# A change to a kernel

A Trainium2 kernel in Tile for eight cores. Each change is traced through the code before it is run; then its result is given, and at the end why.

## The inputs

From the reference program:

~~~python
D_MODEL = 1024
BATCH = 1
SEQ = 512
DEPTH = 2
GRID_W = 64
CTX_LEN = 256
N_MOD = 9
D_FF = 2816
MACARON = 0.5
A_HEADS = 8
QK_NOPE = 64
QK_ROPE = 32
V_DIM = 64
Q_RANK = 384
KV_RANK = 256
A_WIDTH = A_HEADS * V_DIM
ATTN_SCALE = 1.0 / math.sqrt(QK_NOPE + QK_ROPE)
ROPE_BASE = 10000.0
Q_BLOCK = 128
CHUNK = 128
B_GROUPS = 4
B_GROUP_CH = 128
B_WIDTH = B_GROUPS * B_GROUP_CH
OFF_KV = Q_RANK
OFF_KR = Q_RANK + KV_RANK
OFF_B = OFF_KR + QK_ROPE
IN_E = OFF_B + 2 * B_WIDTH
CONV_W = 31
LN_EPS = 1e-5
RMS_EPS = 1e-6
ALPHA = (2 * DEPTH) ** 0.25
BETA = (8 * DEPTH) ** -0.25
N_EVEN = (DEPTH + 1) // 2
N_ODD = DEPTH // 2
kernel_name = "hybrid_mla_gmlp_conformer_dit"
_first_inputs = setup_float32
_narrow_inputs = setup_float32
~~~

The reference program's inputs, by name, type and shape, before any split over the cores:

~~~text
x: bfloat16 [1, 512, 1024]
c: bfloat16 [1, 1024]
ctx: bfloat16 [1, 256, 1024]
c_ctx: bfloat16 [1024]
w_mod: bfloat16 [2, 1024, 9216]
b_mod: bfloat16 [2, 9216]
ln_g: bfloat16 [2, 3, 1024]
ln_b: bfloat16 [2, 3, 1024]
ffn_w13: bfloat16 [2, 2, 1024, 5632]
ffn_w2: bfloat16 [2, 2, 2816, 1024]
e_w_in: bfloat16 [1, 1024, 1696]
e_q_norm: bfloat16 [1, 384]
e_kv_norm: bfloat16 [1, 256]
e_w_q_up: bfloat16 [1, 384, 768]
e_w_kv_up: bfloat16 [1, 256, 1024]
e_sgu_g: bfloat16 [1, 512]
e_sgu_b: bfloat16 [1, 512]
e_w_s: bfloat16 [1, 4, 128, 128]
e_b_s: bfloat16 [1, 4, 128]
e_w_out: bfloat16 [1, 1024, 1024]
o_w_pw1: bfloat16 [1, 1024, 2048]
o_b_pw1: bfloat16 [1, 2048]
o_w_dw: bfloat16 [1, 31, 1024]
o_b_dw: bfloat16 [1, 1024]
o_ln_g: bfloat16 [1, 1024]
o_ln_b: bfloat16 [1, 1024]
o_w_out: bfloat16 [1, 1024, 1024]
o_b_out: bfloat16 [1, 1024]
~~~

## The kernel

This version passes the check below. Parts that the changes do not touch are left out, as marked.

~~~python
import math
import ml_dtypes
import numpy as np
import concourse.bass as bass
from concourse import mybir
BF = mybir.dt.bfloat16
F32 = mybir.dt.float32
F16 = mybir.dt.float16
I32 = mybir.dt.int32
ACT = mybir.ActivationFunctionType
ALU = mybir.AluOpType
AX = mybir.AxisListType
# ... lines 13 to 15 left out
SCALE = 1.0 / math.sqrt(96.0)
# ... lines 17 to 54 left out
def _build(tc, nc, pool, psum, ins, out):
    V, S, T, P = nc.vector, nc.scalar, nc.tensor, nc.gpsimd
    def sb(shape, dt, name, tag=None, bufs=1):
        return pool.tile(shape, dt, name=name, tag=tag or name, bufs=bufs)
    def ps(shape, dt, tag, name=None):
        return psum.tile(shape, dt, name=name or tag, tag=tag, bufs={"gu": 2, "y": 3, "m": 3}[tag])
    def coll(out_ap, in_ap, stream, **kw):
        with tc.collective(replica_groups=G8, shared_outs=[out_ap], sems=1, stream=stream) as cc:
            (r,) = cc.sems
            inc = cc.remote_dma_broadcast_einops(out_ap, in_ap, remote_sem=r, **kw)
            cc.wait_inc(r, inc, acquire=[out_ap])
# ... lines 66 to 72 left out
    def mark(name, ins_):
        ev[name] = ins_.ins
    def load(dst, src, after=None):
# ... lines 76 to 95 left out
    def load_x(b, after=None):
# ... lines 97 to 100 left out
    ones1k = sb([128, 128], BF, "ones1k")
    V.memset(ones1k[:], 1.0 / 1024)
    ones_f = sb([128, 128], F32, "ones_f")
    V.memset(ones_f[:], 1.0)
    warm = sb([128, 1], F32, "warm")
# ... lines 106 to 119 left out
    def alloc_w13(l, f):
        w13[l, f] = sb([128, 8, 2, 352], BF, f"w13_{l}{f}", tag="w13", bufs=2)
    def load_w13(l, f, h, after, us=(0, 1)):
        for u in us:
            load(w13[l, f][:, 4 * h:4 * h + 4, u, :],
                 ins["ffn_w13"][l, f, 512 * h:512 * h + 512, bass.ds(pid * 352 + u * 2816, 352)].rearrange("(k p) c -> p k c", p=128),
                 after)
    def load_w2(l, f, after):
        t = sb([128, 3, 1024], BF, f"w2_{l}{f}", tag="w2", bufs=2)
        load(t[:, 0:2, :], ins["ffn_w2"][l, f, 0:256, :].rearrange("(c p) d -> p c d", p=128), after)
        load(t[0:96, 2, :], ins["ffn_w2"][l, f, 256:352, :], after)
        w2[l, f] = t
    def warm_up(n, tag):
        p = ps([128, 4, 128], F32, tag)
        for _ in range(n):
# ... lines 135 to 188 left out
    def x_modulate(b, pp):
        h = sb([128, 8, 256], F16, f"h0_{b}", tag=f"hx{b}", bufs=1)
        w = 1 if b == 2 else 0
        for k in range(4):
            V.tensor_scalar(h[:, k, :], pp[0][:, k, :], sc1[:, k, w:w + 1], mods[0, 0][:, k, w:w + 1],
                            op0=ALU.mult, op1=ALU.add)
            S.activation(h[:, 4 + k, :], pp[1][:, k, :], ACT.Identity, bias=mods[0, 0][:, 4 + k, w:w + 1],
                         scale=sc1[:, 4 + k, w:w + 1])
# ... lines 197 to 212 left out
    w_in = sb([128, 8, 1696], BF, "w_in", tag="wbig")
# ... lines 214 to 236 left out
    PT = None
# ... lines 238 to 243 left out
    def ffn(b, hk, l, f, gates, hooks={}):
# ... lines 245 to 251 left out
        for c in range(3):
            m = ms[c]
            gu = ps([128, 2, 256], F32, "gu")
            gus = [gu[:, 0, :], gu[:, 1, :]]
            if c != 1:
                gus[1] = ps([128, 256], F32, "m")[:]
            for ks in ((range(4), range(4, 8)) if c == 0 else (range(8),)):
                for u in range(2):
                    for k in ks:
                        T.matmul(gus[u][0:m], lhsT=wg[:, k, u, c * 128:c * 128 + m], rhs=hk(k),
# ... lines 262 to 268 left out
            if c == 0:
                mark(f"sg{l}{f}{b}", a)
# ... lines 271 to 275 left out
        def mm(bank, n, fe, j, cs):
            if bank not in ys:
                ys[bank] = ps([128, n, 256], F32, {3: "gu", 4: "m"}.get(bank, "y"), "ys")
            for c in cs:
                T.matmul(ys[bank][:, j, :], lhsT=wd[0:ms[c], c, fe * 128:(fe + 1) * 128],
                         rhs=hid[0:ms[c], c, :], start=(c == 0), stop=(c == 2))
        def evac(bank, fe, j, on_act):
            o = send[fe // 4][:, :, fe % 4, :]
            s_ = ys[bank][:, j, :].rearrange("p (s i) -> p s i", s=8)
            if on_act:
                mark(f"ev{l}{f}{b}", S.activation(o, s_, ACT.Identity, scale=gt()[:, fe:fe + 1]))
            else:
                mark(f"ev{l}{f}{b}+", V.tensor_scalar(o, s_, gt()[:, fe:fe + 1], None, op0=ALU.mult))
        recv = [sb([128, 8, 4, 32], F16, f"recv{b}{q}", tag=f"recv{b}{q}") for q in range(2)]
        def exchange(q):
            coll(recv[q][:], send[q][:], f"s{b}{q}", rearrange="R p S k i -> S p R k i")
# ... lines 292 to 310 left out
    def keep_busy(n):
        p = ps([128, 4, 128], F32, "m")
        for _ in range(n):
            T.matmul(p[:], lhsT=ident[:], rhs=ident[:].unsqueeze(1).to_broadcast([128, 4, 128]), start=True, stop=True)
    def square(z, n, key, zz=None, ks=(slice(0, 8),)):
        if zz is None:
            zz = sb([128, 8, 2, n], F16, "zz" + key, tag=f"zz{n}", bufs=2)[:]
        for k in ks:
            S.activation(zz[:, k, 1, :], z[:, k, :], ACT.Square, scale=1.0 / 32)
            V.tensor_copy(zz[:, k, 0, :], z[:, k, :])
        return zz
    HALF = (slice(0, 4), slice(4, 8))
    def square_half(hf, z, q):
        if q == 0:
            zzs[hf] = sb([128, 8, 2, 32], F16, "zz", tag="zz32", bufs=2)[:]
        square(z, 32, "", zzs[hf], (HALF[q],))
    def mid(ap, n):
        return ap.unsqueeze(1).to_broadcast([128, 8, n])
    def rsqrt(v, shape, key, fill=()):
        w = sb([*shape[:1], 4, *shape[1:]], F32, "rw" + key, tag="rw" + key, bufs=2)
        y, g, m = (w[:, i] for i in range(3))
        fill = list(fill)
        V.tensor_scalar(y.bitcast(I32), v.bitcast(I32), -0.5, 1597463007.0, op0=ALU.mult, op1=ALU.add)
        if fill:
            fill.pop(0)()
        V.scalar_tensor_tensor(g, v, 0.5, y, op0=ALU.mult, op1=ALU.mult)
        if fill:
            fill.pop(0)()
        V.tensor_tensor(m, g, y, op=ALU.mult)
        if fill:
            fill.pop(0)()
        V.scalar_tensor_tensor(y, m, -1.5, y, op0=ALU.add, op1=ALU.mult)
        V.scalar_tensor_tensor(g, m, -1.5, g, op0=ALU.add, op1=ALU.mult)
        V.tensor_tensor(m, g, y, op=ALU.mult)
        V.scalar_tensor_tensor(y, m, -1.5, y, op0=ALU.add, op1=ALU.mult)
        return y
# ... lines 347 to 350 left out
    RC = (2.18895399, -2.19052002, 1.31417755, -0.312612339)
    def rsqrt_gen(v, y, g, m):
        V.tensor_scalar(y.bitcast(I32), v.bitcast(I32), -0.5, 1597463007.0, op0=ALU.mult, op1=ALU.add)
        yield
        V.tensor_tensor(g, v, y, op=ALU.mult)
        yield "A"
        V.tensor_tensor(m, g, y, op=ALU.mult)
        yield
        V.scalar_tensor_tensor(g, m, RC[2] / RC[3], m, op0=ALU.add, op1=ALU.mult)
        yield
        V.scalar_tensor_tensor(g, g, RC[1] / RC[3], m, op0=ALU.add, op1=ALU.mult)
        yield
        V.scalar_tensor_tensor(y, g, RC[0] / RC[3], y, op0=ALU.add, op1=ALU.mult)
        yield "B"
    def mean_stats(zz, n):
        st = ps([128, 2, n], F32, "m")
        for k in range(8):
            T.matmul(st[:], lhsT=ones1k[:], rhs=zz[:, k, :, :], start=(k == 0), stop=(k == 7))
        return st
    def ln_gen(zz, z, n, A, B, dst, cb=None, late=None, scaled_late=False):
# ... lines 371 to 376 left out
        yield
        def center(h):
            k = slice(4 * h, 4 * h + 4)
            V.tensor_tensor(x[:, k, :], z[:, k, :], st[:, 0, :].unsqueeze(1).to_broadcast([128, 4, n]), op=ALU.subtract)
        def scaled(h):
            k = slice(4 * h, 4 * h + 4)
            V.tensor_tensor(t[:, k, :], x[:, k, :], A[:, k].unsqueeze(2).to_broadcast([128, 4, n]), op=ALU.mult)
        V.tensor_copy(ms[:, 0, :], st[:, 0, :])
        yield
        center(0)
        yield
        V.scalar_tensor_tensor(ms[:, 1, :], ms[:, 0, :], -1.0, ms[:, 0, :], op0=ALU.mult, op1=ALU.mult)
        yield
        center(1)
        yield
        V.scalar_tensor_tensor(ms[:, 2, :], st[:, 1, :], 1024.0, ms[:, 1, :], op0=ALU.mult, op1=ALU.add)
        yield
        scaled(0)
        yield
        V.tensor_scalar(ms[:, 2, :], ms[:, 2, :], 1e-5, 1e-5, op0=ALU.add, op1=ALU.max)
        yield
        scaled(1)
        yield
        yield from rsqrt_gen(ms[:, 2, :], y, g, m)
        for q in range(2):
            k = slice(4 * q, 4 * q + 4)
            V.scalar_tensor_tensor(t[:, k, :], t[:, k, :], RC[3], y.unsqueeze(1).to_broadcast([128, 4, n]),
                                   op0=ALU.mult, op1=ALU.mult)
            yield
        for q in range(2):
            k = slice(4 * q, 4 * q + 4)
            V.tensor_tensor(dst[:, k, :], t[:, k, :], B[:, k].unsqueeze(2).to_broadcast([128, 4, n]), op=ALU.add)
            if cb:
                cb(q)
            if q == 0:
                yield
        if late:
            def go():
                A2, B2, dst2, cb2 = late
                if scaled_late:
                    P.tensor_tensor(x[:], x[:], bc(A2, n), op=ALU.mult)
                    P.tensor_tensor(x[:], x[:], mid(y, n), op=ALU.mult)
                    P.tensor_tensor(dst2, x[:], bc(B2, n), op=ALU.add)
# ... lines 420 to 423 left out
                V.scalar_tensor_tensor(t2[:], t2[:], RC[3], mid(y, n), op0=ALU.mult, op1=ALU.mult)
# ... lines 425 to 427 left out
        yield
    def run(gen, upto=None):
        for mark_ in gen:
            if upto is not None and mark_ == upto:
                return
    def step(gen, n):
        for _ in range(n):
            next(gen, None)
    def merge(a, b):
        for _ in a:
            next(b, None)
        run(b)
    hk = [None] * 3
    def allgather_h(b, h):
        r = sb([128, 2, 8, 4, 32], F16, f"hh{b}", tag=f"hx{b}", bufs=1)
        hk[b] = lambda k: r[:, k // 4, :, k % 4, :]
        def go(q):
            coll(r[:, q], h[:, 4 * q:4 * q + 4, :], (f"s{b}", f"s{b}0")[q], repeat="R p k i -> S p R k i")
        return go
    def coef(l, i, l2, j, w):
        g = PT[:, (l * 3 + i) * 8:(l * 3 + i) * 8 + 8]
        bb = PT[:, 48 + (l * 3 + i) * 8:48 + (l * 3 + i) * 8 + 8]
# ... lines 450 to 457 left out
    def lng(l, i):
        o = (l * 3 + i) * 8
        return PT[:, o:o + 8], PT[:, 48 + o:48 + o + 8]
# ... lines 461 to 464 left out
    def post1_split(b, key):
        z = sb([128, 8, 32], F32, "z", bufs=2)
        for q in range(2):
            p = ps([128, 4, 32], F32, ("m", "gu")[q], "sums")
            k = HALF[q]
            for r in range(8):
                T.matmul(p[:], lhsT=ident[:], rhs=rec[b][q][:, r, :, :], start=(r == 0), stop=(r == 7))
            mark(f"z{key}{b}", V.scalar_tensor_tensor(z[:, k, :], lat[b][:, k, :], ALPHA, p[:], op0=ALU.mult, op1=ALU.add))
            square_half(b, z, q)
            yield
        zs[b] = z
    def sum_half(b, q):
        if q == 0:
            sums[b] = ps([128, 8, 32], F32, "m")
        for r in range(8):
            T.matmul(sums[b][:, 4 * q:4 * q + 4, :], lhsT=ident[:], rhs=rec[b][q][:, r, :, :], start=(r == 0), stop=(r == 7))
    def post1(b, key="", qs=(0, 1)):
        def go():
            for q in qs:
# ... lines 484 to 486 left out
            mark(f"z{key}{b}", V.scalar_tensor_tensor(z[:], lat[b][:], ALPHA, p[:], op0=ALU.mult, op1=ALU.add))
# ... lines 488 to 499 left out
    def post2(b, cf, lg):
        def go():
            fins[b] = post2_gen(b, cf, lg)
            run(fins[b], "A")
        return go
    fins = [None] * 3
    def fin(b, upto=None):
        return lambda: run(fins[b], upto)
# ... lines 508 to 512 left out
    def own_rows():
        nonlocal PT
        po = ps([128, 8, 96], BF, "m")
        for k in range(8):
            T.transpose(po[:, k, :], xown[:, k * 128:(k + 1) * 128], ident[0:96, 0:96])
        for b in (2, 0, 1):
            lat[b] = sb([128, 8, 32], F32, f"lat0_{b}", tag=f"lat{b}", bufs=1)
            V.tensor_copy(lat[b][:], po[:, :, b * 32:(b + 1) * 32])
    def params():
        nonlocal PT
        PT = transpose_params(stg0, 128, "PT")
        gl = sb([128, 8], F32, "gl")
        V.tensor_scalar(gl[:], lng(0, 0)[0], RC[3], None, op0=ALU.mult)
        box["gl"] = gl[:]
    rec[2] = ffn(2, lambda k: h0[2][:, k, :], 0, 0, lambda: box["g00c"], {
        "c0": [gate_send, loads_late],
        "c2": [gate_recv],
        "w0": [lambda: x_modulate(0, x_transpose(0))],
        "w2": [own_rows],
    })
    load_win(0, "ev002")
    w_qup = sb([128, 3, 768], BF, "w_qup", tag="w_qup")
    w_kvup = sb([128, 2, 1024], BF, "w_kvup", tag="wm0a")
    ropeT = sb([128, 2, 64], F32, "ropeT")
# ... lines 537 to 542 stand in the diff
        box["cfc"] = coef(0, 0, 0, 1, 1)
        box["cfl"] = coef(0, 0, 0, 1, 0)
        box["cf1"] = coef(0, 1, 0, 2, 0)
        box["g1"] = gate(0, 1, 0, 1.0)
        box["g02"] = gate(0, 2, 0, 32.0)
    h1 = sb([128, 2, 8, 64], F16, "h1")
    hc = sb([128, 2, 8, 32], F16, "hc")
    def post0(b):
        def go():
            A, B = box["cfc"] if b == 2 else box["cfl"]
            hf32 = sb([128, 8, 32], F32, "hf32", tag="tmp", bufs=2)
            if b == 2:
                hi, lo = hc[:, 0, :, :], hc[:, 1, :, :]
            else:
                hi, lo = (h1[:, q, :, 32 * b:32 * b + 32] for q in range(2))
            def split(q):
                k = slice(4 * q, 4 * q + 4)
                S.copy(hi[:, k, :], hf32[:, k, :])
                if q:
                    for p in range(2):
                        k = slice(4 * p, 4 * p + 4)
                        V.tensor_tensor(lo[:, k, :], hf32[:, k, :], hi[:, k, :], op=ALU.subtract)
            fins[b] = ln_gen(zzs[b], zs[b], 32, A, B, hf32[:], split, lat_part(b, box["gl"], lng(0, 0)[1]) if b < 2 else None, True)
            run(fins[b], "A")
        return go
    rec[0] = ffn(0, lambda k: h0[0][:, k, :], 0, 0, lambda: box["g00l"], {
# ... lines 569 to 573 left out
        "end": [fin(2)],
    })
    wqr = sb([128, 3, 2, 256], BF, "wqr")
    wkr = sb([128, 8, 2, 96], BF, "wkr", tag="x", bufs=2)
    def mix_kr(q):
        def go():
            kk = slice(4 * q, 4 * q + 4)
            V.tensor_copy(wkr[:, kk, 0, 64:96], w_in[:, kk, 640:672])
            wsrc = w_in[:, kk, 640:672].rearrange("p k (a t) -> p k a t", t=2)
# ... lines 583 to 586 left out
    def mix_q():
        src = w_qup[:].rearrange("p k (h c) -> p k h c", h=8)[:, :, :, 64:96]
        for k in range(3):
            P.tensor_copy(wqr[:, k, 0, :].rearrange("p (h j) -> p h j", h=8), src[:, k, :, :])
            for t in range(2):
                d = wqr[:, k, 1, :].rearrange("p (h a t) -> p h a t", h=8, t=2)[:, :, :, t]
                P.tensor_copy(d, src[:, k, :, :].rearrange("p h (a t) -> p h a t", t=2)[:, :, :, 1 - t])
    P.memset(wkr[:], 0.0)
    Wm = sb([64, 8, 4, 2, 32], BF, "Wm", tag="hx2")
    P.memset(Wm[:], 0.0)
    def gate_weights():
        pws = ps([128, 4, 32], BF, "m")
        for g in range(4):
            T.transpose(pws[:, g, :], wsn[:, g, :], ident[0:32, 0:32])
        box["pws"] = sb([128, 4, 32], BF, "wsT")
        V.tensor_copy(box["pws"][:], pws[:])
    def gate_fill(r0, r1):
        def go():
            for r in range(r0, r1):
                s_ = r % 4
                for ab in range(2):
                    S.activation(Wm[32 * ab:32 * ab + 32, r, :, ab, :], box["pws"][32 * s_:32 * s_ + 32, :, :],
                                 ACT.Identity, scale=maskT[32 * s_:32 * s_ + 32, r:r + 1])
        return go
# ... lines 611 to 615 left out
    rec[1] = ffn(1, lambda k: h0[1][:, k, :], 0, 0, lambda: box["g00l"], {
        "g1": [post1(0, "0")],
        "c1": [post0(0), gate_fill(1, 2)],
        "c0": [gate_weights, gate_fill(0, 1)],
        "c2": [mix_kr(0), mix_kr(1), fin(0, "B")],
    })
    def proj(n, hh, col, chunks, passes=1):
        p = ps([128, chunks, n], F32, "m")
        for c in range(chunks):
            for q in range(passes):
                for k in range(8):
                    T.matmul(p[:, c, :], lhsT=w_in[:, k, col + c * 128:col + (c + 1) * 128], rhs=hh[:, q, k, :],
                             start=(k == 0 and q == 0), stop=(k == 7 and q == passes - 1))
        return p
    def rms_a(p, chunks, n, gcol, dim, key):
        sq = sb([128, chunks, n], F32, "sq" + key)
        mark("sq" + key, S.activation(sq[:], p[:], ACT.Square, scale=float(dim) ** -0.5))
        pg = sb([128, chunks, n], F32, "pg" + key)
        V.tensor_tensor(pg[:], p[:], PT[:, gcol:gcol + chunks].unsqueeze(2).to_broadcast([128, chunks, n]), op=ALU.mult)
        return sq, pg
    def rms_b(st, sq, chunks):
        for c in range(chunks):
            T.matmul(st, lhsT=ones_f[:], rhs=sq[:, c, :], start=(c == 0), stop=(c == chunks - 1))
    def rms_c(jobs, scale=1.0):
        os_ = [sb([128, 2, ch, n], F16, "rn" + key) for _, _, ch, n, key in jobs]
        for r, pg, ch, n, _ in jobs:
            V.scalar_tensor_tensor(pg[:], pg[:], scale, r.unsqueeze(1).to_broadcast([128, ch, n]),
                                   op0=ALU.mult, op1=ALU.mult)
        for (r, pg, ch, n, _), o in zip(jobs, os_):
            V.tensor_copy(o[:, 0, :, :], pg[:])
        for (r, pg, ch, n, _), o in zip(jobs, os_):
            V.tensor_tensor(o[:, 1, :, :], pg[:], o[:, 0, :, :], op=ALU.subtract)
        return os_
    def kr_proj(n, hh, which):
        p = ps([96, n], F32, "y")
        for q in range(2):
            for k in range(8):
                T.matmul(p[:], lhsT=wkr[:, k, which, :], rhs=hh[:, q, k, :],
                         start=(k == 0 and q == 0), stop=(k == 7 and q == 1))
        return p
    def kv_up(n, ckvn, tag="m"):
        p = ps([128, 8, n], F32, tag)
        for h in range(8):
            for c in range(2):
                for q in range(2):
                    T.matmul(p[:, h, :], lhsT=w_kvup[:, c, h * 128:(h + 1) * 128], rhs=ckvn[:, q, c, :],
                             start=(c == 0 and q == 0), stop=(c == 1 and q == 1))
        return p
    R = slice(64, 96)
    def put_kv(dst, kp):
        S.copy(dst[0:64, :, 2, :], kp[64:128, :, :])
        S.copy(dst[0:64, :, 0, :], kp[0:64, :, :])
        yield
        V.tensor_tensor(dst[0:64, :, 1, :], kp[0:64, :, :], dst[0:64, :, 0, :], op=ALU.subtract)
    def put_kr(dst, kr, n):
        krs = sb([96, 2, n], F16, f"krs{n}")
        V.tensor_copy(krs[R, 0, :], kr)
        V.tensor_tensor(krs[R, 1, :], kr, krs[R, 0, :], op=ALU.subtract)
        for q in range(2):
            V.tensor_copy(dst[64:96, :, q, :], krs[R, q, :].unsqueeze(1).to_broadcast([32, 8, n]))
    kvs = sb([96, 8, 3, 64], F16, "kvs", tag="modrc")
    P.memset(kvs[64:96, :, 2, :], 0.0)
    ckvs = sb([96, 8, 3, 32], F16, "ckvs")
    P.memset(ckvs[64:96, :, 2, :], 0.0)
# ... lines 680 to 687 stand in the diff
    step(z1, 1)
# ... lines 689 to 702 stand in the diff
    sgu_b = sb([64, 512], BF, "sgu_b")
    stg2 = sb([72, 128], BF, "stg2")
    stg3 = sb([31, 128], BF, "stg3")
    w_eo = sb([128, 8, 1024], BF, "w_eo", tag="wout")
    load(sgu_g[:], ins["e_sgu_g"][0:1, :].to_broadcast([64, 512]), "ev001")
    load(sgu_b[:], ins["e_sgu_b"][0:1, :].to_broadcast([64, 512]), "ev001")
    for ab in range(2):
        load(bsrow[0:1, :, ab, :], ins["e_b_s"][0:1, :, :], "ev001")
    load(stg2[:], ins["b_mod"][1].rearrange("(k f) -> k f", f=128), "ev001")
    load(stg3[:], ins["o_w_dw"][0], "ev001")
# ... lines 713 to 749 stand in the diff
        V.tensor_tensor(kt[R, 1, :], k1[R, :], ropeT[R, 1, :], op=ALU.mult)
        yield
        V.tensor_tensor(kt[R, 0, :], kt[R, 0, :], kt[R, 1, :], op=ALU.add)
        yield
        V.tensor_copy(krs[R, 0, :], kt[R, 0, :])
# ... lines 755 to 775 stand in the diff
            for c in range(3):
# ... lines 777 to 818 stand in the diff
    V.bn_aggr(bag[:, 0:2], bst[:])
    V.tensor_scalar(bag[:, 2:3], bag[:, 1:2], 1e-5, None, op0=ALU.add)
# ... lines 821 to 827 stand in the diff
    V.tensor_scalar(rwv[:, 1:2], rwv[:, 0:1], RC[3], None, op0=ALU.mult)
    V.scalar_tensor_tensor(rwv[:, 2:3], bag[:, 0:1], -1.0, rwv[:, 1:2], op0=ALU.mult, op1=ALU.mult)
    VT = sb([128, 6, 65], F16, "VT")
    P.memset(VT[:, :, 64:65], 1.0)
    vfl = sb([64, 768], F16, "vfl", tag="x", bufs=2)
    def values_in(o, src, n):
        S.copy(vfl[:, o:o + n].rearrange("p (r t) -> p r t", r=8), src[0:64, :, 2, :])
    def values(o, n):
        vtp = ps([128, n // 128, 64], F16, "m")
        for j in range(n // 128):
            T.transpose(vtp[:, j, :], vfl[:, o + 128 * j:o + 128 + 128 * j], ident_h[0:64, 0:64])
        S.copy(VT[:, o // 128:(o + n) // 128, 0:64], vtp[:])
    values_in(512, ckvr, 256)
    values(512, 256)
    values_in(0, kvr, 512)
    S.activation(vg[:], vg[:], ACT.Identity, bias=rwv[:, 2:3], scale=rwv[:, 1:2])
    P.tensor_tensor(vg[:], vg[:], sgu_g[:], op=ALU.mult)
    vn = sb([64, 512], F16, "vn")
    mark("vn", P.tensor_tensor(vn[:], vg[:], sgu_b[:], op=ALU.add))
    vrv = sb([64, 8, 512], F16, "vrv", tag="vrv")
    coll(vrv[:], vn[:], "s1", repeat="R p c -> S p R c")
    box["vrv"] = vrv
    for hl in range(2):
# ... lines 851 to 859 stand in the diff
    def scores_l(c):
        sL[c] = ps([128, 8, 64], F32, "y")
        scores(sL[c][:], c, lambda kl: kvr[:, :, kl, :])
    def scores_c(c):
        sC[c] = ps([128, 256], F32, "gu")
        scores(sC[c][:].rearrange("p (r t) -> p r t", r=8), c, lambda kl: ckvr[:, :, kl, :])
    def max_l(c):
        V.tensor_reduce(mx[:, c, 0:1], sL[c][:], axis=AX.XY, op=ALU.max)
# ... lines 868 to 878 stand in the diff
            PTt[c // 2] = sb([128, 6, 256], F16, "PTt", tag=f"hx{c // 2}")
        o = PTt[c // 2][:, :, 128 * (c % 2):128 * (c % 2) + 128]
        for i, copy in enumerate(copies):
            pt = ps([128, 3, 128], F16, "m")
            for j in range(3):
                T.transpose(pt[:, j, :], Pm[c][:, (3 * i + j) * 128:(3 * i + j + 1) * 128], ident_h[:])
            copy(o[:, 3 * i:3 * i + 3, :], pt[:])
    arec = []
    pos, ons = [None] * 4, [None] * 4
    def pv_mm(c):
        pos[c] = ps([128, 65], F32, "m")
        for j in range(6):
            T.matmul(pos[c][:], lhsT=PTt[c // 2][:, j, 128 * (c % 2):128 * (c % 2) + 128], rhs=VT[:, j, :],
                     start=(j == 0), stop=(j == 5))
    rs = [None] * 4
    def pv_sum(c):
        rs[c] = sb([128, 1], F32, "rsum", bufs=2)
        V.reciprocal(rs[c][:], pos[c][:, 64:65])
    def pv_norm(c, on_act=False):
        ons[c] = sb([128, 64], F16, "on", bufs=2)
        if on_act:
            S.activation(ons[c][:], pos[c][:, 0:64], ACT.Identity, scale=rs[c][:])
        else:
            V.tensor_scalar(ons[c][:], pos[c][:, 0:64], rs[c][:], None, op0=ALU.mult)
    def pv_send(hf):
        pt = ps([64, 2, 128], F16, "m")
        for cc in range(2):
            T.transpose(pt[:, cc, :], ons[2 * hf + cc][:], ident_h[:])
        asend = sb([64, 8, 32], F16, "asend", bufs=2)
        mark(f"as{hf}", (V.tensor_copy, S.copy)[hf](asend[:].rearrange("p s i -> p (s i)"), pt[:].rearrange("p c t -> p (c t)")))
        ar = sb([64, 8, 32], F16, f"arecv{hf}")
        coll(ar[:], asend[:], f"s{hf}", rearrange="R p S i -> S p R i")
        arec.append(ar)
    g1 = box["g1"]
    def gating_a(g0, g1):
# ... lines 914 to 916 left out
        for g in range(g0, g1):
            T.matmul(pg[:, g, :], lhsT=ones64[:], rhs=bsrow[:, g, :, :], start=True, stop=False)
            for r in range(8):
                T.matmul(pg[:, g, :], lhsT=box["vrv"][:, r, g * 128:(g + 1) * 128], rhs=Wm[:, r, g, :, :],
# ... lines 921 to 926 left out
    def acat(hf):
        acs[hf] = sb([128, 4, 32], F16, f"acat{hf}")
        for e in range(2):
            mark(f"acat{hf}", (V.tensor_copy, S.copy)[hf](acs[hf][64 * e:64 * e + 64, :, :], arec[hf][:].rearrange("p (c e) i -> p e c i", e=2)[:, e, :, :]))
    def gating_b(hf):
        pys[hf] = [ps([128, 4, 32], F32, t) for t in ("y", "gu")]
        for h in range(2):
            T.matmul(pys[hf][h][:], lhsT=zrow[:], rhs=ones64[0:1, 0:1].unsqueeze(2).to_broadcast([1, 4, 32]), start=True, stop=False)
            for f in range(4):
                for c in range(4):
                    T.matmul(pys[hf][h][:, f, :], lhsT=w_eo[:, 4 + c, (4 * h + f) * 128:(4 * h + f + 1) * 128],
                             rhs=box["bT"][:, c, 32 * hf:32 * hf + 32], start=False, stop=False)
    def wout_mm(hf):
        for h in range(2):
            for f in range(4):
                for c in range(4):
                    T.matmul(pys[hf][h][:, f, :], lhsT=w_eo[:, c, (4 * h + f) * 128:(4 * h + f + 1) * 128],
                             rhs=acs[hf][:, c, :], start=False, stop=(c == 3 and f == 3))
    def wout_z(hf):
        z = sb([128, 8, 32], F32, "z", bufs=2)
        for q in range(2):
            k = HALF[q]
            V.tensor_tensor(z[:, k, :], pys[hf][q][:], g1[:, k].unsqueeze(2).to_broadcast([128, 4, 32]), op=ALU.mult)
            yield
            V.scalar_tensor_tensor(z[:, k, :], lat[hf][:, k, :], ALPHA, z[:, k, :], op0=ALU.mult, op1=ALU.add)
            yield
            square_half(hf, z, q)
        zs[hf] = z
    def load_wm1(a, b, after):
        for h in range(a, b):
            load(wm1[:, 1152 * h:1152 * h + 1152], ins["w_mod"][1, :, 1152 * h: 1152 * (h + 1)], after)
    load_wm1(0, 2, "Q0")
    scores_c(0)
    scores_l(0)
    values(0, 512)
    scores_l(1)
# ... lines 963 to 968 stand in the diff
    max_c(1)
    max_all(1)
    exps(1)
    scores_l(2)
    transposed(0, (S.copy, S.copy))
    scores_c(2)
    max_l(2)
    max_c(2)
    max_all(2)
    load_wm1(2, 4, "mx2")
    exps(2)
    scores_l(3)
    max_l(3)
    transposed(1, (V.tensor_copy, V.tensor_copy))
    pv_mm(0)
    pv_sum(0)
    pv_norm(0)
    scores_c(3)
    pv_mm(1)
# ... lines 988 to 994 left out
    transposed(2, (S.copy, V.tensor_copy))
# ... lines 996 to 1000 left out
    transposed(3, (S.copy, S.copy))
# ... lines 1002 to 1004 left out
    step(wz, 3)
    pv_sum(2)
    step(wz, 1)
    pv_sum(3)
    run(wz)
# ... lines 1010 to 1015 left out
    keep_busy(4)
    acat(1)
    wout_mm(1)
    fin(0)()
    run(wout_z(1))
    run_later()
    keep_busy(6)
# ... lines 1023 to 1028 left out
    D = sb([128, 31, 128], BF, "D", tag="vrv")
# ... lines 1030 to 1033 left out
    def mod1_coef():
# ... lines 1035 to 1040 left out
        V.tensor_tensor(gb[:], box["g11"][:], PT[:, 117:125], op=ALU.mult)
        box["gb"] = gb
        hb = sb([128, 1], F32, "hb")
        V.tensor_scalar(hb[:], PT[:, 127:128], 0.5, None, op0=ALU.mult)
# ... lines 1045 to 1051 left out
    rec[0] = ffn(0, hk[0], 0, 1, g02, {"c0": [p01[1], mod1_mm], "g1": [mod1_send],
                                        "h2": [lambda: step(fins[1], 3)], "c2": [fin(1), run_later], "end": [mod1_recv]})
    alloc_w13(1, 0)
    load_w13(1, 0, 0, "sg010")
    load_w13(1, 0, 1, "sg010")
    rec[1] = ffn(1, hk[1], 0, 1, g02, {
        "c0": [lambda: sum_half(0, 0)], "g1": [post1(0, "", (1,))], "s1": [p02[0]],
        "h2": [lambda: step(fins[0], 2)], "c2": [fin(0)], "end": [mod1_coef, run_later, diags(0, 10)]})
    load_w2(1, 0, "sg011")
    w_pw = sb([128, 8, 2, 128], BF, "w_pw", tag="w_qup")
# ... lines 1062 to 1064 left out
    rec[0] = ffn(0, hk[0], 1, 0, lambda: box["g10"], {
        "c0": [lambda: sum_half(1, 0)], "g1": [post1(1, "", (1,))], "s1": [p02[1]],
        "h2": [lambda: step(fins[1], 2)], "c2": [fin(1)], "end": [run_later, diags(10, 21)]})
    brow = sb([32, 1024], BF, "brow", tag="fo", bufs=2)
    load(brow[:], ins["ln_b"][1, 2:3, :].to_broadcast([32, 1024]), "sg100")
    w_oo = sb([128, 8, 1024], BF, "w_oo", tag="wout")
# ... lines 1071 to 1074 left out
    rec[1] = ffn(1, hk[1], 1, 0, box["g10"], {
        "c0": [lambda: sum_half(0, 0)], "g1": [post1(0, "", (1,))], "s1": [p10[0]],
        "h2": [lambda: step(fins[0], 2)], "c2": [fin(0)], "end": [run_later, diags(21, 31)]})
    alloc_w13(1, 1)
    load_w13(1, 1, 0, "sg101")
    load_w13(1, 1, 1, "sg101")
    load_w2(1, 1, "sg101")
    csend = sb([128, 2, 8, 32], F16, "csend", tag="ckvs")
    crecv = [sb([128, 8, 32], F16, f"crecv{b}", tag=("ckvr", "crecv1")[b]) for b in range(2)]
    hb = box["hb"]
    def pw_mm(gu, rhs, u):
        for k in range(8):
            T.matmul(gu[:, u, :], lhsT=w_pw[:, k, u, :], rhs=rhs(k), start=(k == 0), stop=(k == 7))
    def pw_tanh(gu, n):
        th = sb([128, n], F32, f"th{n}", tag="tmp", bufs=2)
        S.activation(th[:], gu[:, 1, :], ACT.Tanh, bias=hb[:], scale=0.5)
        V.tensor_scalar(th[:], th[:], 1.0, None, op0=ALU.add)
        return th
    def pw_out(gu, th, o, a, b):
        V.scalar_tensor_tensor(Y[:, o + a:o + b], gu[:, 0, a:b], PT[:, 126:127], th[:, a:b], op0=ALU.add, op1=ALU.mult)
    def conv(p, n0, n1, t0=0, t1=31):
        for t in range(t0, t1):
            T.matmul(p[:], lhsT=D[:, t, :], rhs=Y[:, n0 + t:n1 + t], start=(t == 0), stop=(t == 30))
# ... lines 1098 to 1100 left out
    gu0 = ps([128, 2, 256], F32, "gu")
# ... lines 1102 to 1105 left out
    keep_busy(1)
    conv(pc0, 0, 241, 0, 4)
    p10[1]()
    fin(1)()
    conv(pc0, 0, 241, 4, 31)
    cflat = csend[:].rearrange("p h s i -> p h (s i)")
    V.tensor_scalar(cflat[:, 0, 0:241], pc0[:], PT[:, 125:126], None, op0=ALU.add)
    run_later()
    keep_busy(6)
    guh = ps([128, 2, 16], F32, "gu")
    for u in (1, 0):
        pw_mm(guh, lambda k: hk[1](k)[:, 0, 0:16], u)
    gu1 = ps([128, 2, 256], F32, "gu")
# ... lines 1119 to 1123 left out
    V.tensor_scalar(cflat[:, 0, 241:256], pc0b[:], PT[:, 125:126], None, op0=ALU.add)
    coll(crecv[0][:], csend[:, 0], "s0", rearrange="R p S h -> S p R h")
# ... lines 1126 to 1132 left out
    def conv_ln(hf, zz):
        ta = sb([128, 8, 32], F32, "ta", tag="tmp", bufs=2)
        tbs[hf] = sb([128, 8, 32], F16, "tb", bufs=2)
        return ln_gen(zz, crecv[hf], 32, PT[:, 101:109], PT[:, 109:117], ta[:],
                      lambda q: S.activation(tbs[hf][:, 4 * q:4 * q + 4, :], ta[:, 4 * q:4 * q + 4, :], ACT.Silu))
    def conv_mm(hf):
        pys[hf] = [ps([128, 4, 32], F32, t) for t in ("y", "gu")]
        for f in range(8):
            for k in range(8):
                T.matmul(pys[hf][f // 4][:, f % 4, :], lhsT=w_oo[:, k, f * 128:(f + 1) * 128], rhs=tbs[hf][:, k, :],
                         start=(k == 0), stop=(k == 7))
    def conv_z(hf):
        z = sb([128, 8, 32], F32, "z", bufs=2)
        for q in range(2):
            k = slice(4 * q, 4 * q + 4)
            V.tensor_tensor(z[:, k, :], pys[hf][q][:], box["g11"][:, k].unsqueeze(2).to_broadcast([128, 4, 32]), op=ALU.mult)
# ... lines 1149 to 1152 left out
    step(ca, 1)
    conv(pc1, 256, 512, 0, 25)
    run(ca)
# ... lines 1156 to 1160 left out
    S.activation(cflat[:, 1, :], pc1[:], ACT.Identity, bias=PT[:, 125:126])
    coll(crecv[1][:], csend[:, 1], "s1", rearrange="R p S h -> S p R h")
    pa = post2_gen(0, lambda: box["cf4"], lambda: lng(1, 1))
    step(pa, 1)
    keep_busy(2)
    run(pa)
    cb = conv_ln(1, square(crecv[1][:], 32, ""))
    keep_busy(14)
    run(cb)
# ... lines 1170 to 1173 left out
    def conv_b2():
        pb.append(post2_gen(1, lambda: box["cf4"], lambda: lng(1, 1)))
        run(pb[0], "A")
    frs = []
    def tail_gen(b):
        zz, z = zzs[b], zs[b]
        st = ps([128, 32], F32, "m")
        for k in range(8):
            T.matmul(st[:], lhsT=ones1k[:], rhs=zz[:, k, 0, :], start=(k == 0), stop=(k == 7))
        sc = ps([32, 2], F32, "m")
        for a in range(2):
            for k in range(8):
                T.matmul(sc[:, a:a + 1], lhsT=zz[:, k, a, :], rhs=ones1k[:, 0:1], start=(k == 0), stop=(k == 7))
        ms = sb([32, 3], F32, "msc", bufs=2)
        w = sb([32, 3], F32, "rwc", bufs=2)
# ... lines 1189 to 1191 left out
        yield
        def center(h):
            k = slice(4 * h, 4 * h + 4)
            V.tensor_tensor(x[:, k, :], z[:, k, :], st[:].unsqueeze(1).to_broadcast([128, 4, 32]), op=ALU.subtract)
        def scaled(h):
            k = slice(4 * h, 4 * h + 4)
            V.tensor_tensor(t[:, k, :], x[:, k, :], gs[:, k].unsqueeze(2).to_broadcast([128, 4, 32]), op=ALU.mult)
# ... lines 1199 to 1206 left out
        yield from rsqrt_gen(ms[:, 2:3], y, g, m)
        pt = ps([32, 8, 128], F16, "m")
        for k in range(8):
            T.transpose(pt[:, k, :], t[:, k, :], ident_h[:])
        yield "T"
        for q in range(2):
            fo = sb([32, 512], BF, "fo2", tag=("sgu_g", "sgu_b")[q])
            V.scalar_tensor_tensor(fo[:], pt[:, 4 * q:4 * q + 4, :].rearrange("p k f -> p (k f)"), y,
                                   brow[:, 512 * q:512 * q + 512], op0=ALU.mult, op1=ALU.add)
            if q == 0:
                fr = sb([32, 2, 8, 512], BF, f"fr{b}", tag=("wout", "wbig")[b])
            coll(fr[:, q], fo[:], (f"s{b}", f"s{b}1")[q], repeat="R p c -> S p R c")
# ... lines 1219 to 1228 left out
    V.tensor_scalar(gs[:], lng(1, 2)[0], RC[3], None, op0=ALU.mult)
    rec[0] = ffn(0, hk[0], 1, 1, box["g12"], {
        "g1": [conv_b], "s1": [conv_b2], "h2": [lambda: step(pb[0], 2)], "c2": [lambda: run(pb[0])], "w2": [run_later],
    })
    rec[1] = ffn(1, hk[1], 1, 1, box["g12"], {
        "c0": [lambda: sum_half(0, 0)], "g1": [post1(0, "", (1,))],
        "c1": [lambda: tg.append(tail_gen(0)), lambda: run(tg[0], "A")],
        "c2": [lambda: run(tg[0], "B")],
        "w1": [lambda: run(tg[0], "T")],
        "end": [lambda: run(tg[0])],
    })
    run(post1_split(1, "f"))
    store("zf1")
    run(tail_gen(1))
    store(None)
~~~

## The check

Each version is built for the chip and then run in the instruction-level simulator with its race detector on. The run must end, and the outputs must be finite and agree with the reference within bounds. A version can fail by a data race, a semaphore race, a deadlock, NaN or inf, wrong values, a read of memory that it has not written, or a refusal by the build. The simulator fills memory that was never written with NaN and refuses most reads of bytes that still belong to an earlier tile. Tile gives a tile its slot at its first write; tiles of one tag take their slots in the order in which the code first writes them, while other ready work may be reordered; a deadlock over slots is found when the kernel is built.

## Change 1, to the kernel above

~~~diff
--- before.py
+++ after.py
@@ -537,6 +537,9 @@
     def mod0b_send():
         box["rc"] = mod_send(wm0b, 48, "0b")
         load_win(1, "part0b")
+        load_w2(0, 1, "part0b")
+        alloc_w13(0, 1)
+        load_w13(0, 1, 0, "part0b", (0,))
     def mod0b_recv():
         mod_recv(0, 24, 48, box["rc"], bm0, "0b")
     def mod0b_coef():
@@ -680,8 +683,14 @@
     load(ropeT[:], rope_d[bass.ds(pid, 1), :, :, :].rearrange("o p a t -> (o p) a t"), "ev001")
     load(w_qup[:], ins["e_w_q_up"][0].rearrange("(k p) c -> p k c", p=128), "ev001")
     mix_q()
+    def split2(x, ch, n, key):
+        o = sb([128, 2, ch, n], F16, "rn" + key)
+        V.tensor_copy(o[:, 0, :, :], x[:])
+        V.tensor_tensor(o[:, 1, :, :], x[:], o[:, 0, :, :], op=ALU.subtract)
+        return o
     ckc = proj(32, hc, 384, 2, 2)
     sqc, pgc = rms_a(ckc, 2, 32, 99, 256, "kc")
+    ckcn = split2(pgc, 2, 32, "kc")
     kc0 = kr_proj(32, hc, 0)
     fin(0)()
     z1 = post1_split(1, "0")
@@ -689,14 +698,23 @@
     run(z1)
     stc = ps([128, 32], F32, "gu")
     rms_b(stc[:], sqc, 2)
-    gate_fill(2, 8)()
-    keep_busy(2)
+    kpc = kv_up(32, ckcn, "gu")
+    gate_fill(2, 3)()
+    wqn = [sb([128, 2, 512], BF, f"wqn{i}", tag=f"recv2{i}") for i in range(2)]
+    wqn = [wqn[0][:, 0, :], wqn[0][:, 1, :], wqn[1][:, 0, :]]
+    for k in range(3):
+        S.copy(wqn[k].rearrange("p (h j) -> p h j", h=8),
+               w_qup[:, k, :].rearrange("p (h c) -> p h c", h=8)[:, :, 0:64])
+    gate_fill(3, 4)()
     post0(1)()
-    fin(1)()
-    keep_busy(12)
-    put_kr(ckvs, kc0[R, :], 32)
     rvc = sb([128, 32], F32, "rvc")
-    V.tensor_scalar(rvc[:], stc[:], 1e-6, None, op0=ALU.add)
+    rwc = sb([128, 3, 32], F32, "rwcx")
+    def ctx_rms():
+        V.tensor_scalar(rvc[:], stc[:], 1e-6, None, op0=ALU.add)
+        yield
+        yield from rsqrt_gen(rvc[:], *(rwc[:, i] for i in range(3)))
+    merge(fins[1], ctx_rms())
+    keep_busy(9)
     run_later()
     ckvr = sb([96, 8, 3, 32], F16, "ckvr")
     sgu_g = sb([64, 512], BF, "sgu_g")
@@ -713,37 +731,39 @@
     for h in range(4):
         load(w_eo[:, 2 * h:2 * h + 2, :],
              ins["e_w_out"][0, 256 * h:256 * h + 256, :].rearrange("(k p) c -> p k c", p=128), "ev001")
-    alloc_w13(0, 1)
     ckv = proj(64, h1, 384, 2, 2)
-    rc_ = rsqrt(rvc[:], [128, 32], "c")
-    (ckcn,) = rms_c([(rc_, pgc, 2, 32, "kc")])
     ss = sb([128, 2, 64], F32, "ss")
     sqk, pgk = rms_a(ckv, 2, 64, 99, 256, "kv")
-    V.tensor_tensor(ss[:, 0, :], sqk[:, 0, :], sqk[:, 1, :], op=ALU.add)
-    load_w13(0, 1, 0, "sqkv")
+    load_w13(0, 1, 0, "sqkv", (1,))
     load_w13(0, 1, 1, "sqkv")
-    load_w2(0, 1, "sqkv")
     cq = proj(64, h1, 0, 3, 2)
     sqq = sb([128, 3, 64], F32, "sqq")
     pgq = sb([128, 3, 64], F32, "pgq")
     S.activation(sqq[:], cq[:], ACT.Square, scale=384.0 ** -0.5)
+    S.activation(warm[:], ones_f[:, 0:1], ACT.Gelu)
+    V.tensor_tensor(ss[:, 0, :], sqk[:, 0, :], sqk[:, 1, :], op=ALU.add)
+    V.tensor_tensor(pgq[:], cq[:], PT[:, 96:99].unsqueeze(2).to_broadcast([128, 3, 64]), op=ALU.mult)
+    cqn = split2(pgq, 3, 64, "q")
+    stk = ps([128, 64], F32, "m")
+    T.matmul(stk[:], lhsT=ones_f[:], rhs=ss[:, 0, :], start=True, stop=True)
+    k0 = kr_proj(64, h1, 0)
     V.tensor_tensor(ss[:, 1, :], sqq[:, 0, :], sqq[:, 1, :], op=ALU.add)
-    S.activation(warm[:], ones_f[:, 0:1], ACT.Gelu)
-    k0 = kr_proj(64, h1, 0)
-    stq = ps([128, 2, 64], F32, "m")
+    rvk = sb([128, 64], F32, "rvk")
+    V.tensor_scalar(rvk[:], stk[:], 1e-6, None, op0=ALU.add)
     V.tensor_tensor(ss[:, 1, :], ss[:, 1, :], sqq[:, 2, :], op=ALU.add)
-    T.matmul(stq[:], lhsT=ones_f[:], rhs=ss[:], start=True, stop=True)
+    stq = ps([128, 64], F32, "gu")
+    T.matmul(stq[:], lhsT=ones_f[:], rhs=ss[:, 1, :], start=True, stop=True)
     k1 = kr_proj(64, h1, 1)
-    kpc = kv_up(32, ckcn, "gu")
-    pv = ps([64, 512], F32, "gu")
-    for k in range(8):
-        T.matmul(pv[:], lhsT=h1[:, 0, k, :], rhs=w_in[:, k, 1184:1696], start=(k == 0), stop=(k == 7))
-    V.tensor_tensor(pgq[:], cq[:], PT[:, 96:99].unsqueeze(2).to_broadcast([128, 3, 64]), op=ALU.mult)
-    rvq = sb([128, 2, 64], F32, "rvq")
-    V.tensor_scalar(rvq[:], stq[:], 1e-6, None, op0=ALU.add)
-    qsd = sb([96, 8, 2, 64], F16, "qsd", tag="qsd")
+    qsd = sb([97, 8, 2, 64], F16, "qsd", tag="qsd")
     kt = sb([96, 2, 64], F32, "kt")
     krs = sb([96, 2, 64], F16, "krs64")
+    rvq = sb([128, 64], F32, "rvq")
+    rwq = sb([128, 3, 2, 64], F32, "rwq")
+    rwh = sb([97, 2, 64], F16, "rwh", tag="rnkc")
+    def q_rms():
+        V.tensor_scalar(rvq[:], stq[:], 1e-6, None, op0=ALU.add)
+        yield
+        yield from rsqrt_gen(rvq[:], *(rwq[:, i, 1, :] for i in range(3)))
     def k_rope():
         V.tensor_tensor(kt[R, 0, :], k0[R, :], ropeT[R, 0, :], op=ALU.mult)
         yield
@@ -755,21 +775,6 @@
         yield
         V.tensor_tensor(krs[R, 1, :], kt[R, 0, :], krs[R, 0, :], op=ALU.subtract)
         yield
-        for q in range(2):
-            V.tensor_copy(kvs[64:96, :, q, :], krs[R, q, :].unsqueeze(1).to_broadcast([32, 8, 64]))
-            yield
-    rwq = sb([128, 3, 2, 64], F32, "rwq")
-    kr_ = k_rope()
-    for _ in rsqrt_gen(rvq[:], *(rwq[:, i] for i in range(3))):
-        next(kr_, None)
-    ckvn, cqn = rms_c([(rwq[:, 0, 0, :], pgk, 2, 64, "kv"), (rwq[:, 0, 1, :], pgq, 3, 64, "q")], RC[3])
-    run(kr_)
-    run(put_kv(ckvs, kpc))
-    coll(ckvr[:], ckvs[:], "s2", rearrange="R p S a t -> S p R a t")
-    vg = sb([64, 512], F32, "vg", tag="fo", bufs=2)
-    S.activation(vg[:], pv[:], ACT.Gelu)
-    kp = kv_up(64, ckvn)
-    q0 = [ps([64, 4, 64], F32, t) for t in ("m", "gu")]
     pr = ps([128, 2, 2, 64], F32, "y")
     for g in range(2):
         for u in range(2):
@@ -777,42 +782,69 @@
                 for q in range(2):
                     T.matmul(pr[:, u, g, :], lhsT=wqr[:, c, u, 128 * g:128 * g + 128], rhs=cqn[:, q, c, :],
                              start=(c == 0 and q == 0), stop=(c == 2 and q == 1))
-    for h in range(8):
+    kg = rsqrt_gen(rvk[:], *(rwq[:, i, 0, :] for i in range(3)))
+    qg = q_rms()
+    step(kg, 2)
+    merge(kg, qg)
+    (ckvn,) = rms_c([(rwq[:, 0, 0, :], pgk, 2, 64, "kv")], RC[3])
+    row = slice(96, 97)
+    P.tensor_scalar(rwq[row, 1, 1, :], rwq[row, 0, 1, :], RC[3], None, op0=ALU.mult)
+    P.tensor_copy(rwh[row, 0, :], rwq[row, 1, 1, :])
+    P.tensor_tensor(rwh[row, 1, :], rwq[row, 1, 1, :], rwh[row, 0, :], op=ALU.subtract)
+    P.tensor_copy(qsd[row, :, :, :], rwh[row, :, :].unsqueeze(1).to_broadcast([1, 8, 2, 64]))
+    run(k_rope())
+    for q in range(2):
+        S.copy(kvs[64:96, :, q, :], krs[R, q, :].unsqueeze(1).to_broadcast([32, 8, 64]))
+    qt = sb([128, 2, 2, 64], F32, "qt")
+    qs = sb([128, 2, 2, 64], F16, "qs")
+    V.tensor_tensor(qt[:], pr[:], ropeT[:].unsqueeze(2).to_broadcast([128, 2, 2, 64]), op=ALU.mult)
+    kp = kv_up(64, ckvn)
+    q0 = ps([128, 4, 64], F32, "m")
+    for p in range(4):
         for c in range(3):
             for q in range(2):
-                T.matmul(q0[h // 4][:, h % 4, :], lhsT=w_qup[:, c, h * 96:h * 96 + 64], rhs=cqn[:, q, c, :],
+                T.matmul(q0[:, p, :], lhsT=wqn[c][:, 128 * p:128 * p + 128], rhs=cqn[:, q, c, :],
                          start=(c == 0 and q == 0), stop=(c == 2 and q == 1))
+    pv = ps([64, 512], F32, "gu")
+    for k in range(8):
+        T.matmul(pv[:], lhsT=h1[:, 0, k, :], rhs=w_in[:, k, 1184:1696], start=(k == 0), stop=(k == 7))
     pu = proj(64, h1, 672, 4)
     kvr = sb([96, 8, 3, 64], F16, "kvr", tag="wm0a")
-    qt = sb([128, 2, 2, 64], F32, "qt")
-    qs = sb([128, 2, 2, 64], F16, "qs")
+    V.tensor_tensor(qt[:, 0, :, :], qt[:, 0, :, :], qt[:, 1, :, :], op=ALU.add)
+    kpn = sb([128, 8, 32], F32, "kpn", tag="tmp", bufs=2)
+    V.scalar_tensor_tensor(kpn[:], kpc[:], RC[3], mid(rwc[:, 0, :], 32), op0=ALU.mult, op1=ALU.mult)
+    V.tensor_copy(qs[:, :, 0, :], qt[:, 0, :, :])
+    V.tensor_tensor(qs[:, :, 1, :], qt[:, 0, :, :], qs[:, :, 0, :], op=ALU.subtract)
+    pkc = put_kv(ckvs, kpn)
+    step(pkc, 1)
+    for hh in range(4):
+        d = qsd[64:96, :, :, :].rearrange("p (g h) a t -> p h g a t", h=4)[:, hh, :, :, :]
+        V.tensor_copy(d, qs[32 * hh:32 * hh + 32, :, :, :])
     pk = put_kv(kvs, kp)
     step(pk, 1)
-    V.tensor_tensor(qt[:], pr[:], ropeT[:].unsqueeze(2).to_broadcast([128, 2, 2, 64]), op=ALU.mult)
+    qn = sb([128, 2, 4, 64], F16, "qn", tag="zz32", bufs=2)
+    S.copy(qn[:, 0, :, :], q0[:])
     run(pk)
     coll(kvr[:], kvs[:], "s1", rearrange="R p S a t -> S p R a t")
-    S.copy(qsd[0:64, 0:4, 0, :], q0[0][:])
-    V.tensor_tensor(qt[:, 0, :, :], qt[:, 0, :, :], qt[:, 1, :, :], op=ALU.add)
-    V.tensor_tensor(qsd[0:64, 0:4, 1, :], q0[0][:], qsd[0:64, 0:4, 0, :], op=ALU.subtract)
-    V.tensor_copy(qs[:, :, 0, :], qt[:, 0, :, :])
-    V.tensor_tensor(qs[:, :, 1, :], qt[:, 0, :, :], qs[:, :, 0, :], op=ALU.subtract)
-    S.copy(qsd[0:64, 4:8, 0, :], q0[1][:])
-    for hh in range(4):
-        d = qsd[64:96, :, :, :].rearrange("p (g h) a t -> p h g a t", h=4)[:, hh, :, :, :]
-        if hh % 2 == 0:
-            S.copy(d, qs[32 * hh:32 * hh + 32, :, :, :])
-        else:
-            V.tensor_copy(d, qs[32 * hh:32 * hh + 32, :, :, :])
-    V.tensor_tensor(qsd[0:64, 4:8, 1, :], q0[1][:], qsd[0:64, 4:8, 0, :], op=ALU.subtract)
+    V.tensor_tensor(qn[:, 1, :, :], q0[:], qn[:, 0, :, :], op=ALU.subtract)
+    for e in range(2):
+        d = qsd[0:64, :, :, :].rearrange("p (h e) a t -> p e h a t", e=2)[:, e, :, :, :]
+        V.tensor_copy(d, qn[64 * e:64 * e + 64, :, :, :].rearrange("p a h t -> p h a t"))
     wm1 = sb([128, 9216], BF, "wm1", tag="wbig")
-    qr_ = sb([96, 8, 2, 64], F16, "qr")
+    qr_ = sb([97, 8, 2, 64], F16, "qr")
     coll(qr_[:], qsd[:], "s0", rearrange="R p S a t -> S p R a t")
+    put_kr(ckvs, kc0[R, :], 32)
+    run(pkc)
+    coll(ckvr[:], ckvs[:], "s2", rearrange="R p S a t -> S p R a t")
+    vg = sb([64, 512], F32, "vg", tag="fo", bufs=2)
+    S.activation(vg[:], pv[:], ACT.Gelu)
     ug = sb([128, 4, 64], F32, "ug")
     S.activation(ug[:], pu[:], ACT.Gelu)
     S.activation(warm[:], ones_f[:, 0:1], ACT.Exp)
     bm1 = transpose_params(stg2, 72, "bm1", True)
     wdw = transpose_params(stg3, 31, "wdw", True)
     keep_busy(6)
+    gate_fill(4, 8)()
     bst = sb([64, 6], F32, "bst")
     V.bn_stats(bst[:], vg[:])
     bag = sb([64, 4], F32, "bag")
@@ -821,7 +853,7 @@
     rwv = sb([64, 3], F32, "rwv")
     rv_ = rsqrt_gen(bag[:, 2:3], *(rwv[:, i:i + 1] for i in range(3)))
     step(rv_, 4)
-    Q = sb([96, 2, 2, 8, 32], F16, "Q", tag="recv10")
+    Q = sb([97, 2, 2, 8, 32], F16, "Q", tag="recv10")
     for hl in range(2):
         mark("Q0", V.tensor_copy(Q[:, hl, 0, :, :], qr_[:, :, hl, 0:32]))
     run(rv_)
@@ -851,9 +883,18 @@
         S.copy(Q[:, hl, 1, :, :], qr_[:, :, hl, 32:64])
     qf = Q[:].rearrange("p l h r i -> p l (h r i)")
     mx = sb([128, 4, 3], F32, "mx")
+    rq = sb([128, 2, 4], F32, "rq")
+    def query_scales():
+        p = ps([128, 4], F32, "m")
+        for c in range(4):
+            for hl in range(2):
+                T.matmul(p[:, c:c + 1], lhsT=qf[96:97, hl, c * 128:(c + 1) * 128], rhs=ones1k[96:97, 0:1],
+                         start=(hl == 0), stop=(hl == 1))
+        V.tensor_scalar(rq[:, 0, :], p[:], -1024 * SCALE, None, op0=ALU.mult)
+        V.tensor_scalar(rq[:, 1, :], p[:], 1024 * SCALE, None, op0=ALU.mult)
     def scores(o, c, rhs):
         for i, (ql, kl) in enumerate(((0, 0), (1, 0), (0, 1))):
-            T.matmul(o, lhsT=qf[:, ql, c * 128:(c + 1) * 128], rhs=rhs(kl), start=(i == 0), stop=(i == 2))
+            T.matmul(o, lhsT=qf[0:96, ql, c * 128:(c + 1) * 128], rhs=rhs(kl), start=(i == 0), stop=(i == 2))
     sL = [None] * 4
     sC = [None] * 4
     Pm = [None] * 4
@@ -868,11 +909,11 @@
     def max_c(c):
         V.tensor_reduce(mx[:, c, 1:2], sC[c][:], axis=AX.X, op=ALU.max)
     def max_all(c):
-        mark(f"mx{c}", V.tensor_scalar(mx[:, c, 2:3], mx[:, c, 0:1], mx[:, c, 1:2], -SCALE, op0=ALU.max, op1=ALU.mult))
+        mark(f"mx{c}", V.tensor_scalar(mx[:, c, 2:3], mx[:, c, 0:1], mx[:, c, 1:2], rq[:, 0, c:c + 1], op0=ALU.max, op1=ALU.mult))
     def exps(c):
         Pm[c] = sb([128, 768], F16, "Pm", tag=f"send{c % 2}", bufs=2)
-        S.activation(Pm[c][:, 0:512], sL[c][:].rearrange("p r t -> p (r t)"), ACT.Exp, bias=mx[:, c, 2:3], scale=SCALE)
-        S.activation(Pm[c][:, 512:768], sC[c][:], ACT.Exp, bias=mx[:, c, 2:3], scale=SCALE)
+        S.activation(Pm[c][:, 0:512], sL[c][:].rearrange("p r t -> p (r t)"), ACT.Exp, bias=mx[:, c, 2:3], scale=rq[:, 1, c:c + 1])
+        S.activation(Pm[c][:, 512:768], sC[c][:], ACT.Exp, bias=mx[:, c, 2:3], scale=rq[:, 1, c:c + 1])
     PTt = [None] * 2
     def transposed(c, copies):
         if c % 2 == 0:
@@ -963,6 +1004,7 @@
     scores_c(1)
     max_c(0)
     max_l(0)
+    query_scales()
     max_all(0)
     exps(0)
     max_l(1)
~~~

### Trace

1. Hunks in order.
 - `mod0b_send`: w2 (0,1), `alloc_w13(0,1)` and the u=0 part of w13 half 0 load earlier, after "part0b".
 - Context section: `split2`; `ckcn` unnormalised (tag "rnkc"); `kpc` moved up on "gu"; `wqn` in tags "recv20"/"recv21"; `ctx_rms`, `rwc` (tag "rwcx"); `put_kr` moved later.
 - Projections: `stk` on "m", `stq` on "gu", `cqn` unnormalised, `qsd` grows to 97 partitions, `rwh` takes tag "rnkc".
 - Queries: `pr` issued earlier on "y"; row 96 written by `P`; `q0` becomes one bank with head pairs; `qn` in "zz32"; `kpn` in "tmp"; the "s2" collective comes last; `gate_fill` is split.
 - Scores: `Q` has 97 partitions, `query_scales` and `rq` are new, contraction uses `qf[0:96]`, and `max_all`/`exps` take pointer scales.

2. Weight loads. Are all parts of w13 (0,1) still loaded? Half 0 u=0 comes in the hook, half 0 u=1 via `(1,)`, and half 1 with both u. `load_win(1, "part0b")` on the line before needs the same event, and `rms_a(..., "kv")` marks "sqkv". Tags "w13" and "w2" have two slots, and (0,0) holds only one of each. The line calling `mod0b_send` is left out. All four w13 pieces and w2 are covered.

3. PSUM "gu", two slots: z1's second "sums", `stc`, `kpc`, `stq`, `pv`. `stc` is released by the first line of `ctx_rms`, before `stq` is written. `pv` needs the slot of `stq` (released by `rvq`) or of `kpc` (released by `kpn`). `kpn` needs `kpc` and `rwc[:, 0, :]`; neither depends on `pv`. There is no cycle whichever slot is chosen.

4. PSUM "y", three slots: `kc0`, `k0`, `k1`, then `pr` as a fourth. `kc0` now lives until `put_kr(ckvs, kc0[R, :], 32)`, far below. Can `pr` ever start? `k0` and `k1` are read only by `k_rope`, whose VectorE operations follow `kg`, `qg` and `rms_c`. Those need `stk`, `stq`, `k0` and `k1`, all on the PE before `pr`. None reads `pr`; the first reader is the `qt` multiply after `run(k_rope())`. So `k0` frees, then `pr` writes. The dependency graph has no cycle.

5. PSUM "m", three slots: `ckv`, `cq`, `stk`, `kp`, `q0`, `pu`. The first three are freed by `rms_a`, `sqq`/`pgq` and `rvk`. The last three occupy exactly three banks, and `put_kv(kvs, kp)` frees `kp` before the transposes need one. `kp` is 8*64*4 = 2048 bytes, one bank. `q0` is 4*64*4 = 1024 bytes.

6. Context keys. `kpc` is the up-projection of unnormalised `ckcn`, a linear map, so a per-token factor may follow it. `stc` comes from all-ones weights, so every partition holds the token's sum. `rsqrt_gen` leaves y without the factor RC[3]; `kpn` multiplies by `RC[3]` and `mid(rwc[:, 0, :], 32)`. `merge(fins[1], ctx_rms())` ends with `run(b)`, so `rwc` is complete. `put_kv(ckvs, kpn)` writes slots 2 and 0 by ScalarE and slot 1 by VectorE, `put_kr` writes rows 64:96 of slots 0 and 1, and the earlier memset covers slot 2. All of it precedes the "s2" collective.

7. Tag reuse. `rwh` is 2*64*2 = 256 bytes; `ckcn` is 2*2*32*2 = 256 bytes, last read by `kpc`, which is already issued. `wqn` tiles are 2*512*2 = 2048 bytes, as are `recv20`/`recv21` (8*4*32*2), whose block-2 sums are consumed before `hc`. `qn` is 1024 bytes, like a "zz32" tile; the third previous and second previous are read by `mean_stats` before `ckv`. `kpn` is 1024 bytes, like `hf32`; those are done after `fins[1]`. The removed `rsqrt(..., "c")` frees about 1 KiB, against 384 + 256 + 32 bytes added, so space does not grow.

8. Query nope part. `wqn[k]` column is 64h + j, so `q0[:, p, :]` has head 2p in rows 0:64 and 2p+1 in rows 64:128. The e loop writes `"p (h e) a t -> p e h a t"` at e: e=0 fills heads 0,2,4,6 from rows 0:64, e=1 fills 1,3,5,7 from 64:128. The source view `"p a h t -> p h a t"` is [64,4,2,64], matching. The rope rows are filled for hh = 0..3 with heads hh and 4+hh. Together rows 0:96 are completely written.

9. Row 96. `q_rms` leaves y in `rwq[:, 0, 1, :]`. GpSimd multiplies row 96 by `RC[3]`, splits it high and low into `rwh`, and copies it over all eight heads. All operands are in SBUF, at partition 96 within one Q7 core. Tile orders GpSimd after VectorE; the write of `rwq[row, 1, 1, :]` reuses the finished g. The "s0" collective then carries 97 partitions. The full increment still gates use through `wait_inc`.

10. `query_scales`. `lhsT=qf[96:97, hl, ...]` is [1,128], `rhs=ones1k[96:97, 0:1]` is [1,1], output [128,1]. Is a start at 96 legal? The Trainium skill's TensorE page allows row positions 0, 32, 64 and 96, and K=1 fits the last strip. For each column c, hl=0 starts and hl=1 adds before the next start clears bits; c=0..3 use separate columns and finished columns keep their data. All writes to that bank come from one row tile. Column order (h r i) equals that of `scores`, so partition p of column c holds the same token. 1/1024 is undone by `1024 * SCALE`.

11. Softmax. Raw scores are r times too small, r positive, so the row maximum commutes with r. `max_all` multiplies by `rq[:, 0, c:c+1]` (negative) and `exps` scales by `rq[:, 1, c:c+1]`. Both pointer scalars are fp32, and `query_scales()` precedes `max_all(0)`. `scores` uses `qf[0:96]`, so row 96 does not enter the dot product, and `kvr`/`ckvr` keep 96 rows.

12. Could F16 splits of unnormalised values overflow? They are projections of a layer-normalised, modulated input with gains, and nothing printed suggests values near 65504; high plus low keeps the precision.

13. Remaining: `gate_fill` covers 0, 1, 2, 3 and 4:8, all before `gating_a`, using Identity only. `kvr` shares "wm0a" with `w_kvup`, whose last read is still `kp`, before it. `kvs` rows 64:96 get q=0,1 by ScalarE before "s1".

14. Weighing. No certain fault was met. The riskiest additions are the fourth "y" tile, closed by `run(k_rope())` not depending on `pr`, and the one-row contraction at partition 96, closed by the legal row position. The version is expected to pass, with some residual doubt over the builder's handling of 97-partition exchanges and slot order.

Verdict before the run: it passes the check (chance of passing: 76 in 100).

### Result

The version passed the check.

## Why change 1 passed

A near version produced NaN or inf:

~~~text
concourse.bass_interp.WorkerFailure: Worker process crashed during simulation: 1 (exit code 1), 2 (exit code 1), 3 (exit code 1), 4 (exit code 1), 7 (exit code 1)
Worker 1 raised bass_rust.NonfiniteError: qsd_1292 has 2 nan elements, 0.01610824742268041%
(The other workers' errors are in this exception's `raised`, and on stderr.)
~~~

From that version to this one (the hunks that bear on the fault; 3 others are left out):

~~~diff
--- before.py
+++ after.py
@@ -877,5 +881,5 @@
     box["vrv"] = vrv
     for hl in range(2):
-        S.copy(Q[:, hl, 1, :, :], qr_[0:96, :, hl, 32:64])
+        S.copy(Q[:, hl, 1, :, :], qr_[:, :, hl, 32:64])
     qf = Q[:].rearrange("p l h r i -> p l (h r i)")
     mx = sb([128, 4, 3], F32, "mx")
@@ -883,17 +887,13 @@
     def query_scales():
         p = ps([128, 4], F32, "m")
-        row = qr_[96:97, :, :, :].rearrange("p r a t -> p r (a t)").bitcast(F32)
-        for ab in range(2):
-            t = sb([97, 8, 32], F32, "rqs", tag="tmp", bufs=2)
-            S.copy(t[96:97, :, :], row[:, :, 32 * ab:32 * ab + 32])
-            for h in range(2):
-                T.matmul(p[:, 2 * ab + h:2 * ab + h + 1],
-                         lhsT=t[96:97, 4 * h:4 * h + 4, :].rearrange("p r i -> p (r i)"),
-                         rhs=ones_f[96:97, 0:1], start=True, stop=True)
-        V.tensor_scalar(rq[:, 0, :], p[:], -SCALE, None, op0=ALU.mult)
-        V.tensor_scalar(rq[:, 1, :], p[:], SCALE, None, op0=ALU.mult)
+        for c in range(4):
+            for hl in range(2):
+                T.matmul(p[:, c:c + 1], lhsT=qf[96:97, hl, c * 128:(c + 1) * 128], rhs=ones1k[96:97, 0:1],
+                         start=(hl == 0), stop=(hl == 1))
+        V.tensor_scalar(rq[:, 0, :], p[:], -1024 * SCALE, None, op0=ALU.mult)
+        V.tensor_scalar(rq[:, 1, :], p[:], 1024 * SCALE, None, op0=ALU.mult)
     def scores(o, c, rhs):
         for i, (ql, kl) in enumerate(((0, 0), (1, 0), (0, 1))):
-            T.matmul(o, lhsT=qf[:, ql, c * 128:(c + 1) * 128], rhs=rhs(kl), start=(i == 0), stop=(i == 2))
+            T.matmul(o, lhsT=qf[0:96, ql, c * 128:(c + 1) * 128], rhs=rhs(kl), start=(i == 0), stop=(i == 2))
     sL = [None] * 4
     sC = [None] * 4
~~~

The easiest place to break is how the query scale reaches the other cores: row 96 of `qsd` travels in an F16 tile through the "s0" exchange. The near version carried fp32 words there: its `query_scales` reads the received copy of that row through `qr_[96:97, :, :, :].rearrange("p r a t -> p r (a t)").bitcast(F32)` (the lines that write the row are among the hunks left out). Any later look at the tile as F16 sees two halves per word, and the low half is arbitrary mantissa bits; five exponent bits all ones make a NaN or inf pattern. The message fits: `qsd_1292 has 2 nan elements, 0.01610824742268041%`. 2 / 0.0001610824742 is about 12416 = 97 * 2 * 64, one destination's slice of `qsd` counted in F16 elements. Row 96 of that slice holds 64 fp32 words, and arbitrary low halves have all five exponent bits set in about one case of 32, so a count of two fits; the message does not name the elements.

This version writes true F16 values: `P.tensor_copy(rwh[row, 0, :], ...)`, the residual by `subtract`, then `P.tensor_copy(qsd[row, :, :, :], ...)`. `query_scales` adds both halves by matmul from `qf[96:97, hl, ...]`. That `qsd` is checked here as F16, the dtype in which the collective reads it, comes from the message's count.

On a chip. No chip run of this version is shown, and a pass in the simulator leaves that open.

The trace in hindsight. 97 * 8 * 2 * 64 is 99328; 12416 is 97 * 2 * 64, one destination's slice of `qsd`. So two F16 elements of that slice were NaN, which the eight-fold broadcast allows.

The forecast was right. Step 9 decided it: the high/low F16 split of row 96 before the "s0" exchange. It did not name the NaN risk of packed fp32 bits.

Step 7's sum of `rwc` (3 * 32 * 4 = 384), `rvk` (256) and `rq` (32) leaves out that `rvq` falls from 512 to 256 bytes, so the net addition is 416. The removed `rsqrt(..., "c")` held 2 * 4 * 32 * 4 = 1024 bytes, of which `tail_gen` keeps only its two 12-byte tiles of tag "rwc", so space does not grow.

Step 12 rested on a guess about value range; the run settles it for these inputs. Steps 2 and 13 rested partly on left-out lines.

To carry over. When fp32 values are packed by `bitcast` into rows of an F16 tile that a collective sends, check whether the halves are finite as F16; here a high/low F16 split was the form that passed.
